# A change to a kernel

A Trainium2 kernel in Tile for eight cores. Each change is traced through the code before it is run; then its result is given, and at the end why.

## The inputs

From the reference program:

~~~python
D_MODEL = 2048
BATCH = 1
SEQ = 256
DEPTH = 1
PLE_DIM = 256
HGRN_HEADS = 8
HGRN_HEAD_DIM = 128
HGRN_WIDTH = HGRN_HEADS * HGRN_HEAD_DIM
HGRN_CHUNK = 64
MOBA_HEADS = 8
MOBA_HEAD_DIM = 128
MOBA_WIDTH = MOBA_HEADS * MOBA_HEAD_DIM
MOBA_BLOCK = 256
MOBA_TOPK = 3
MOBA_QBLOCK = 64
ROPE_THETA = 10000.0
N_GROUPS = 4
EXPERTS_PER_GROUP = 8
N_EXPERTS = N_GROUPS * EXPERTS_PER_GROUP
TOPK_IN_GROUP = 2
D_EXPERT = 512
MOE_ROW_BLOCK = 128
IN_COLS = 4 * HGRN_WIDTH + 3 * MOBA_WIDTH + 2 * D_MODEL
EPS = 1e-6
NEG_INF = -1e30
kernel_name = "hybrid_hgrn2_moba_hmoe_block"
_drawn_inputs = setup_float32
def setup_float32(seed: int = 0) -> dict:
    key = jax.random.key(0)
    ks = jax.random.split(key, 20)
    f32 = jnp.float32
    nrm = lambda k, shape, s: jax.random.normal(k, shape, f32) * s
    gain = lambda k, shape: 1.0 + 0.02 * jax.random.normal(k, shape, f32)
    return {
        "x": nrm(ks[0], (BATCH, SEQ, D_MODEL), 1.0),
        "p": nrm(ks[1], (DEPTH, BATCH, SEQ, PLE_DIM), 1.0),
        "norm_mix_g": gain(ks[2], (DEPTH, D_MODEL)),
        "w_in": nrm(ks[3], (DEPTH, D_MODEL, IN_COLS), D_MODEL ** -0.5),
        "hgrn_lb_raw": nrm(ks[4], (DEPTH + 1, HGRN_WIDTH), 0.5),
        "hgrn_norm_g": gain(ks[5], (DEPTH, HGRN_HEAD_DIM)),
        "w_up_hgrn": nrm(ks[6], (DEPTH, HGRN_WIDTH, D_MODEL), HGRN_WIDTH ** -0.5),
        "w_up_moba": nrm(ks[7], (DEPTH, MOBA_WIDTH, D_MODEL), MOBA_WIDTH ** -0.5),
        "w_out": nrm(ks[8], (DEPTH, D_MODEL, D_MODEL), D_MODEL ** -0.5),
        "norm_ffn_g": gain(ks[9], (DEPTH, D_MODEL)),
        "w_router_group": nrm(ks[10], (DEPTH, D_MODEL, N_GROUPS), D_MODEL ** -0.5),
        "w_router_expert": nrm(ks[11], (DEPTH, D_MODEL, N_EXPERTS), D_MODEL ** -0.5),
        "w_exp_gate": nrm(ks[12], (DEPTH, N_EXPERTS, D_MODEL, D_EXPERT), D_MODEL ** -0.5),
        "w_exp_up": nrm(ks[13], (DEPTH, N_EXPERTS, D_MODEL, D_EXPERT), D_MODEL ** -0.5),
        "w_exp_down": nrm(ks[14], (DEPTH, N_EXPERTS, D_EXPERT, D_MODEL), D_EXPERT ** -0.5),
        "norm_ple_g": gain(ks[15], (DEPTH, D_MODEL)),
        "w_ple_gate": nrm(ks[16], (DEPTH, D_MODEL, D_MODEL), D_MODEL ** -0.5),
        "w_ple_proj": nrm(ks[17], (DEPTH, PLE_DIM, D_MODEL), PLE_DIM ** -0.5),
        "norm_final_g": gain(ks[18], (D_MODEL,)),
    }
def setup_float32(seed=0):
    import zlib
    import numpy as np
    out = dict(_drawn_inputs(seed))
    spreads = {}
    factors = {'hgrn_norm_g': 3.319, 'norm_ple_g': 49.601, 'norm_final_g': 8.09, 'norm_ffn_g': 2.817}
    for name, (base, spread) in spreads.items():
        noise = np.random.default_rng([zlib.crc32(name.encode()), seed]).standard_normal(out[name].shape)
        drawn = base * np.exp(spread * noise) if base else spread * noise
        out[name] = __import__('jax').numpy.asarray(drawn.astype(out[name].dtype))
    for name, factor in factors.items():
        out[name] = (out[name] * factor).astype(out[name].dtype)
    return out
def setup_inputs():
    return {k: jnp.asarray(v).astype(jnp.bfloat16) for k, v in setup_float32(0).items()}
~~~

## The kernel

This version passes the check below. Parts that the changes do not touch are left out, as marked.

~~~python
import numpy as np
from contextlib import ExitStack
import concourse.bass as bass
import concourse.tile as tile
from concourse import mybir
from concourse.libnrt import PhysicalAddress, get_dma_mask_from_physical, logical_to_physical_core_id
BF = mybir.dt.bfloat16
H16 = mybir.dt.float16
F32 = mybir.dt.float32
U8 = mybir.dt.uint8
I8 = mybir.dt.int8
I32 = mybir.dt.int32
A = mybir.ActivationFunctionType
O = mybir.AluOpType
AX = mybir.AxisListType
ET = mybir.EngineType
ALL8 = ("core_a", "core_b", "hbm")
GROUPS = [list(range(8))]
EPS = 1e-6
RK = 2.5247633
RS = RK * RK / 256.0
D = 2048
STEP = 32
NLE = "natural_log_exp_and_others"
EXPSET = "exp_and_others"
# ... lines 26 to 42 left out
def _trig():
    inv = (10000.0 ** (-np.arange(64, dtype=np.float32) / np.float32(64))).astype(np.float32)
    ang = np.arange(256, dtype=np.float32)[None, :] * inv[:, None]
    return np.concatenate([np.cos(ang), np.sin(ang)], 1).astype(np.float16)
def kernel(tc, ins, outs):
    nc = tc.nc
    trig_d = nc.inline_tensor(_trig(), name="cst_trig")
    pid = nc.partition_id()
    V, S, G, T, SP = nc.vector, nc.scalar, nc.gpsimd, nc.tensor, nc.sync
    w_in = ins["w_in"][0]
    with ExitStack() as ctx:
# ... lines 54 to 57 left out
        def ps(shape, dt=F32):
            return pp.tile(shape, dt, name="ps", tag="ps")
        def sb(name, shape, dt=F32, tag=None, bufs=None):
            if tag is None:
                return mp.tile(shape, dt, name=name)
            return mp.tile(shape, dt, name=name, tag=tag, bufs=bufs or 1)
        def tmp(name, shape=(128, 256), dt=F32):
            return mp.tile(list(shape), dt, name=name, tag="t1", bufs=8)
        def big(name, tag, dt, pat, **kw):
            n = 4160 if dt in (BF, H16) else 2080
            t = mp.tile([128, n], dt, name=name, tag=tag)
            return t[:, 0:n - n // 65].rearrange(pat, **kw)
        dmas = []
        def wload(srcs, shape, sub=None, into=None, grain=512):
            t = wp.tile([128] + shape, BF, name="w", tag="w") if into is None else into
            dsts = [t[:]] if sub is None else sub(t)
            for d_, s_ in zip(dsts, srcs):
                n_ = d_.shape[1]
                m_ = max(1, n_ * d_.shape[2] // grain)
                for h_ in range(m_):
# ... lines 78 to 80 left out
                    if len(dmas) >= ahead:
                        tc.add_manual_dep(
                            i_.ins, dmas[-ahead].ins.name,
                            mybir.DependencyInfo(mybir.DependencyClass.Sync, mybir.DependencyReason.DATA),
                            reason="pace the weight stream",
                        )
                    dmas.append(i_)
            return t
        def allgather(stream, send, recv, pat="R p f -> S p R f", behind=None):
            with tc.collective(replica_groups=GROUPS, shared_outs=[recv], sems=1, stream=stream) as cc:
                (r,) = cc.sems
                inc = cc.remote_dma_broadcast_einops(recv, send, remote_sem=r, repeat=pat)
                if behind is not None:
                    tc.add_manual_dep(cc.last_trigger.ins, behind.ins.name,
                                      mybir.DependencyInfo(mybir.DependencyClass.NoSync, mybir.DependencyReason.SCHED_ONLY),
                                      reason="the smaller exchange first")
                cc.wait_inc(r, inc, acquire=[recv])
            return cc.last_trigger
        def alltoall(stream, send, recv):
            with tc.collective(replica_groups=GROUPS, shared_outs=[recv], sems=1, stream=stream) as cc:
                (r_,) = cc.sems
                inc = cc.remote_dma_broadcast_einops(recv, send, remote_sem=r_, rearrange="R p S f -> S p R f")
                cc.wait_inc(r_, inc, acquire=[recv])
        def to_rank0(stream, sends, recv, sums, sums_recv):
            with tc.collective(replica_groups=GROUPS, shared_outs=[recv[:, 0], recv[:, 1], *sums_recv], sems=6, stream=stream) as cc:
                def share(a):
                    inc = cc.remote_dma_broadcast_einops(sums_recv[a], sums[a], remote_sem=cc.sems[2 + a], local_sem=cc.sems[4 + a],
                                                         repeat="R p f -> S p R f")
                    cc.wait_inc(cc.sems[2 + a], inc, acquire=[sums_recv[a]])
                share(0)
                for arm in tc.SwitchCoreId([ET.Pool], n=256):
                    rank = arm.logical % 8
                    to = logical_to_physical_core_id(arm.logical - rank, arm.node_id_4, trn_type="TRN2")
                    pa, mask = PhysicalAddress.from_phys(to), get_dma_mask_from_physical(arm.pa.phys, to)
                    for a in range(2):
                        cc.remote_dma(recv[:, a, rank, :], sends[a], remote_sem=cc.sems[a], pid=pa.pnc, routing_id=pa.rid,
                                      dma_engine_mask=mask)
                        if rank == 0:
                            n = 0
                            for k in range(8):
                                src = logical_to_physical_core_id(arm.logical + k, arm.node_id_4, trn_type="TRN2")
                                n += bin(get_dma_mask_from_physical(src, to)).count("1")
                            cc.wait_inc(cc.sems[a], n, acquire=[recv[:, a]])
                share(1)
                for a in range(2):
                    cc.wait_inc(cc.sems[4 + a], nc.gpsimd.remote_dma_broadcast_local_sem_inc, acquire_for_writing=[sums[a]],
                                block_collective=True)
        def swap(stream, send, recv):
            with tc.collective(replica_groups=GROUPS, shared_outs=[recv], sems=1, stream=stream) as cc:
                (r,) = cc.sems
                for arm in tc.SwitchCoreId([ET.Pool], n=256):
                    rank = arm.logical % 8
                    to = logical_to_physical_core_id(arm.logical - rank + (rank ^ 1), arm.node_id_4, trn_type="TRN2")
                    pa, mask = PhysicalAddress.from_phys(to), get_dma_mask_from_physical(arm.pa.phys, to)
                    cc.remote_dma(recv, send, remote_sem=r, pid=pa.pnc, routing_id=pa.rid, dma_engine_mask=mask)
                    back = get_dma_mask_from_physical(to, arm.pa.phys)
                    cc.wait_inc(r, bin(back).count("1"), acquire=[recv])
        def kp(ap):
            return ap.rearrange("(k p) c -> p k c", p=128)
        ctx.enter_context(tc.manual_schedule(engines={ET.PE, ET.Activation, ET.DVE, ET.SP}))
        x_sb = big("x_sb", "B0", BF, "p (a d) -> p a d", a=2)
        xs = ins["x"][0].rearrange("(a p) d -> p a d", p=128)
        for a in range(2):
            SP.dma_start(out=x_sb[:, a, :], in_=xs[:, a, :])
        rows = sb("rows", [19, 128], BF)
        S.dma_start(out=rows[0:16, :], in_=ins["norm_mix_g"][0].rearrange("(k p) -> k p", p=128))
        SP.dma_start(out=rows[16:17, :], in_=ins["hgrn_norm_g"][:, :])
        SP.dma_start(out=rows[17:19, :], in_=ins["hgrn_lb_raw"][:, :])
# ... lines 149 to 151 left out
        V.tensor_scalar(out=identb_[:], in0=diff[:], scalar1=0.0, scalar2=None, op0=O.is_equal)
        V.tensor_scalar(out=trib_[:], in0=diff[:], scalar1=0.0, scalar2=None, op0=O.is_gt)
# ... lines 154 to 158 left out
        V.tensor_copy(out=iota_[:], in_=tcol[:, 0:32])
        iotab = iota_[:]
        slot_i32 = sb("slot_i32", [128, 1], I32)
        V.tensor_scalar(out=slot_i32[:], in0=srow[:, 0:1], scalar1=31, scalar2=None, op0=O.bitwise_and)
        slot_i = sb("slot_i", [128, 1])
        V.tensor_copy(out=slot_i[:], in_=slot_i32[:])
        xbits = sb("xbits", [128, 128], I32, tag="t1", bufs=8)
        V.tensor_tensor(out=xbits[:], in0=srow[:], in1=tcol[:], op=O.bitwise_xor)
        xf = sb("xf", [128, 128], tag="t1", bufs=8)
        V.tensor_mul(out=xf[:], in0=xbits[:], in1=trib)
        V.tensor_scalar(out=xbits[:], in0=xf[:].bitcast(I32), scalar1=23, scalar2=None, op0=O.logical_shift_right)
        cstm = sb("cstm", [128, 8, 128], U8)
        V.tensor_copy(out=cstm[:, 0, :], in_=identb)
# ... lines 172 to 174 left out
        V.tensor_scalar(out=neg[:], in0=diff[:], scalar1=-64.0, scalar2=None, op0=O.is_equal)
        V.scalar_tensor_tensor(out=rotb, in0=diff[:], scalar=64.0, in1=neg[:], op0=O.is_equal, op1=O.subtract)
        own_, oth_, pair_ = pid % 2, (pid + 1) % 2, (pid // 2) * 256
        def pair_cols(base):
            return [wload([kp(w_in[kk * 1024:(kk + 1) * 1024, bass.ds(pair_ + base, 256)])], [8, 256], grain=1024) for kk in range(2)]
# ... lines 180 to 186 left out
        for nm, base in (("a", 7168), ("b", 9216)):
            for kk in range(2):
                w_g[nm, kk] = wload([kp(w_in[kk * 1024:(kk + 1) * 1024, bass.ds(pid * 256 + base, 256)])], [8, 256], grain=1024)
        w_uh = wload([kp(ins["w_up_hgrn"][0])], [8, 256])
        w_um = wload([kp(ins["w_up_moba"][0])], [8, 256])
# ... lines 192 to 201 left out
        G.tensor_copy(out=identf[:], in_=identb)
        identh = sb("identh", [128, 128], H16)
        G.tensor_copy(out=identh[:], in_=identb)
        ehot_ = sb("ehot", [128, 4], BF)
        G.affine_select(out=ehot_[:], in_=onesb[:, 0:4], pattern=[[-32, 4]], compare_op=O.is_ge, fill=0.0, base=0, channel_multiplier=1)
        G.affine_select(out=ehot_[:], in_=ehot_[:], pattern=[[32, 4]], compare_op=O.is_ge, fill=0.0, base=31, channel_multiplier=-1)
        ehot = ehot_[:]
        twice = sb("twice", [64, 2, 64], H16)
        G.tensor_copy(out=twice[:], in_=identb[0:64, 0:64].unsqueeze(1).to_broadcast([64, 2, 64]))
        causal = sb("causal", [128, 128])
        G.tensor_scalar(out=causal[:], in0=trib, scalar1=-1e30, scalar2=None, op0=O.mult)
# ... lines 213 to 217 left out
        S.activation(out=jk[0][:], in_=x_sb[:, 0, :], func=A.Square, accum_out=ss0[:, 0:1])
# ... lines 219 to 221 left out
        V.tensor_copy(out=par[:], in_=pr[:])
        g_mix, g_hn, lbr = par[:, 0:16], par[:, 16:17], par[:, 17:19]
        V.scalar_tensor_tensor(out=jk[1][:], in0=x_sb[:, 1, :], scalar=1.0, in1=x_sb[:, 1, :], op0=O.mult, op1=O.mult,
                               accum_out=ss0[:, 1:2])
# ... lines 226 to 238 left out
        V.tensor_sub(out=th[:], in0=lbr[:, 0:1], in1=lbr[:, 1:2])
        V.tensor_scalar(out=th[:], in0=th[:], scalar1=-80.0, scalar2=None, op0=O.max)
# ... lines 241 to 256 left out
        S.dma_start(out=rows2[0:2, :], in_=ins["norm_ple_g"][0].rearrange("(k p) -> k p", p=128))
        S.dma_start(out=rows2[2:4, :], in_=ins["norm_ffn_g"][0].rearrange("(k p) -> k p", p=128))
        gffn_b = sb("gffn_b", [128, 256], BF)
        grow = sb("grow", [1, 512], BF)
        S.dma_start(out=grow[:, 0:256], in_=ins["norm_ffn_g"][:, :])
        S.dma_start(out=grow[:, 256:512], in_=ins["norm_final_g"][:].rearrange("(a d) -> a d", a=1))
        S.dma_start(out=wr_b[:, :, 0:4], in_=kp(ins["w_router_group"][0]))
        S.dma_start(out=wr_b[:, :, 4:36], in_=kp(ins["w_router_expert"][0]))
        xo = sb("xo", [128, 2, 256], BF)
        G.tensor_copy(out=xo[:], in_=x_sb[:, :, bass.ds(pid * 256, 256)])
        S.preload_act_table_set(EXPSET)
        lb = sb("lb", [128, 1])
        V.tensor_scalar(out=lb[:], in0=th[:], scalar1=1.0, scalar2=None, op0=O.add)
        V.reciprocal(out=lb[:], in_=lb[:])
        hA = sb("hA", [128, 1])
        V.tensor_scalar(out=hA[:], in0=lb[:], scalar1=-0.5, scalar2=0.5, op0=O.mult, op1=O.add)
        hB = sb("hB", [128, 1])
        V.tensor_scalar(out=hB[:], in0=lb[:], scalar1=0.5, scalar2=0.5, op0=O.mult, op1=O.add)
        gn = sb("gn", [128, 1])
        V.tensor_scalar(out=gn[:], in0=g_hn, scalar1=0.5, scalar2=None, op0=O.mult)
        def projT(w, two, mid=None):
            p_ = ps([128, 256])
            for kt in range(16):
                T.matmul(p_[:], lhsT=w(kt), rhs=xh[:, kt, :], start=kt == 0, stop=kt == 15 and not two)
                if two:
                    T.matmul(p_[:], lhsT=w(kt), rhs=xl[:, kt, :], start=False, stop=kt == 15)
                if mid is not None:
                    mid(kt)
            return p_
        def pair_proj(w, two, blocks=(0, 1), p_=None, mid=None):
            p_ = ps([128, 512]) if p_ is None else p_
            for kt in range(16):
                for b in blocks:
                    w_ = w[kt // 8][:, kt % 8, b * 128:(b + 1) * 128]
                    o_, first, last = p_[:, b * 256:(b + 1) * 256], kt == 0 and b == blocks[0], kt == 15 and b == blocks[-1]
                    T.matmul(o_, lhsT=w_, rhs=xh[:, kt, :], start=first, stop=last and not two)
                    if two:
                        T.matmul(o_, lhsT=w_, rhs=xl[:, kt, :], start=False, stop=last)
                if kt == 7 and mid is not None:
                    mid()
            return p_
        prb = ps([128, 256])
        p_fq = pair_proj(w_fq, False, mid=lambda: T.matmul(prb[:], lhsT=onesf[:, 0:128], rhs=dg[:].rearrange("p a t -> p (a t)"),
                                                           start=True, stop=True))
        rsB = sb("rsB", [128, 256])
        V.tensor_copy(out=rsB[:], in_=prb[:])
        cosR = sb("cosR", [128, 256], tag="cosR")
        sinR = sb("sinR", [128, 256])
        def flat(t):
            return t[:].rearrange("p k t -> p (k t)")
        def mine(t):
            return flat(t)[:, bass.ds(own_ * 256, 256)]
        def theirs(t):
            return flat(t)[:, bass.ds(oth_ * 256, 256)]
        def share(stream, p_, both, recv):
            z = tmp("z_" + stream)
            V.tensor_mul(out=z[:], in0=p_[:, bass.ds(oth_ * 256, 256)], in1=rsB[:])
            swap(stream, z[:], recv[:])
            V.tensor_mul(out=mine(both), in0=p_[:, bass.ds(own_ * 256, 256)], in1=rsB[:])
# ... lines 316 to 318 left out
        def gate_z(p_, name):
            z = tmp(name)
            V.tensor_mul(out=z[:], in0=p_[:], in1=rsB[:])
            return z
        def tanh_half(z, name, out=None):
            t_ = tmp(name) if out is None else out
            S.activation(out=t_[:] if out is None else out, in_=z, func=A.Tanh, scale=0.5)
            return t_
        t_fq = sb("t_fq", [128, 2, 256], tag="x1")
        S.activation(out=mine(t_fq), in_=mine(z_fq), func=A.Tanh, scale=0.5)
        S.activation(out=theirs(t_fq), in_=r_fq[:], func=A.Tanh, scale=0.5)
        V.tensor_copy(out=theirs(z_fq), in_=r_fq[:])
        zq = z_fq[:, 1, :]
        fg = tmp("fg")
        V.tensor_scalar(out=fg[:], in0=t_fq[:, 0, :], scalar1=hA[:, 0:1], scalar2=hB[:, 0:1], op0=O.mult, op1=O.add)
        V.tensor_scalar(out=fg[:], in0=fg[:], scalar1=1e-19, scalar2=None, op0=O.max)
        kk_ = sb("kk", [128, 256], tag="kk")
        V.tensor_scalar(out=kk_[:], in0=fg[:], scalar1=-1.0, scalar2=1.0, op0=O.mult, op1=O.add)
        kk16 = sb("kk16", [128, 256], H16)
        G.tensor_copy(out=kk16[:], in_=kk_[:])
        q2 = sb("q2", [128, 256], tag="q2")
        V.scalar_tensor_tensor(out=q2[:], in0=t_fq[:, 1, :], scalar=1.0, in1=zq, op0=O.add, op1=O.mult)
        q16 = sb("q16", [128, 256], H16)
        G.tensor_copy(out=q16[:], in_=q2[:])
        S.preload_act_table_set(NLE)
        lf = tmp("lf")
        S.activation(out=lf[:], in_=fg[:], func=A.Ln)
        bb = sb("bb", [128, 256], tag="bb")
        V.tensor_tensor_scan(out=bb[:], data0=onesf[:], data1=lf[:], initial=0.0, op0=O.mult, op1=O.add)
# ... lines 348 to 369 left out
        def level(l):
            p_s = ps([128, 2, 128])
            for i in range(2):
                sl = slice(i * 128, (i + 1) * 128)
                if l < 0:
                    T.matmul(p_s[:, i, :], lhsT=kk16[:, sl], rhs=q16[:, sl], start=True, stop=True)
                else:
                    T.matmul(p_s[:, i, :], lhsT=kd[:, l, sl], rhs=qd[:, l, sl], start=True, stop=True)
            V.copy_predicated(out=acc[:], mask=cstm[:, l + 1:l + 2, :].to_broadcast([128, 2, 128]), data=p_s[:])
        def gate_proj(nm, j, two, mid=None):
            return projT(lambda kt: w_g[nm, kt // 8][:, kt % 8, j * 128:(j + 1) * 128], two, mid)
        V.tensor_mul(out=cosR[:], in0=p_tr[:, 0:256], in1=rsB[:])
        V.tensor_mul(out=sinR[:], in0=p_tr[:, 256:512], in1=rsB[:])
# ... lines 383 to 391 left out
        V.tensor_copy(out=par2[:], in_=pr2[:])
        g_ple, g_ffn = par2[:, 0:2], par2[:, 2:4]
        V.tensor_scalar(out=g_ple, in0=g_ple, scalar1=1.0 / 32.0, scalar2=None, op0=O.mult)
# ... lines 395 to 398 left out
        V.tensor_copy(out=wrs[:, :, 0:36], in_=wr[:])
        V.tensor_sub(out=wrs[:, :, 36:72], in0=wr[:], in1=wrs[:, :, 0:36])
# ... lines 401 to 403 left out
        def fold_T(g):
            pt = ps([128, 2, 2, 128], BF)
            for i in range(2):
                for j in range(2):
                    T.transpose(pt[:, i, j, :], w_o[g // 4][:, 2 * (g % 4) + i, j * 128:(j + 1) * 128], identb)
            wTs[g] = mp.tile([128, 2, 2, 128], BF, name="wT", tag="t1", bufs=8)
            S.activation(out=wTs[g][:], in_=pt[:], func=A.Copy)
        def fold(g):
            if g % 4 == 0:
                wTs["p"] = ps([128, 4, 2, 36])
            pw = wTs["p"]
            for i in range(2):
                for j in range(2):
                    for h in range(2):
                        T.matmul(pw[:, g % 4, i, :], lhsT=wTs[g][:, i, j, :], rhs=wrs[:, j, h * 36:(h + 1) * 36],
                                 start=g % 4 == 0 and i + j + h == 0, stop=g % 4 == 3 and i + j + h == 3)
            if g % 4 == 3:
                S.activation(out=sndW[:, g - 3:g + 1], in_=pw[:], func=A.Copy)
        def x_logits():
            pt = ps([128, 2, 256], BF)
            for j in range(2):
                for a in range(2):
                    T.transpose(pt[:, j, a * 128:(a + 1) * 128], xo[:, a, j * 128:(j + 1) * 128], identb)
            xoT = mp.tile([128, 2, 256], BF, name="xoT", tag="t1", bufs=8)
            S.activation(out=xoT[:], in_=pt[:], func=A.Copy, scale=2.0)
            pl = ps([36, 256])
            for j in range(2):
                for h in range(2):
                    T.matmul(pl[:], lhsT=wrs[:, j, h * 36:(h + 1) * 36], rhs=xoT[:, j, :], start=j + h == 0, stop=j + h == 2)
            S.activation(out=lgx[:], in_=pl[:], func=A.Copy)
# ... lines 434 to 454 left out
        def rope(who, out):
            ra, rb = tmp("ra"), tmp("rb")
            V.tensor_mul(out=ra[:], in0=p_kq[:, bass.ds(who * 256, 256)], in1=cosR[:])
            V.tensor_mul(out=rb[:], in0=p_r[:, bass.ds(who * 256, 256)], in1=sinR[:])
            V.tensor_add(out=out, in0=ra[:], in1=rb[:])
# ... lines 460 to 466 left out
        V.tensor_copy(out=theirs(z_vg), in_=r_vg[:])
        V.tensor_mul(out=gt["b"][:, 0, :], in0=p_gb0[:], in1=rsB[:])
        p_vh = ps([128, 2, 128])
        vh = sb("vhh", [128, 2, 128], tag="kk")
        def between(kt):
            if kt % 2 == 0 and kt < 12:
                fold_T(2 + kt // 2)
                fold(kt // 2)
            if kt == 5:
                for a in range(2):
                    T.transpose(p_vh[:, a, :], z_vg[:, 0, a * 128:(a + 1) * 128], identf[:])
                S.activation(out=vh[:], in_=p_vh[:], func=A.Copy)
# ... lines 479 to 484 left out
        V.tensor_scalar(out=og3[:], in0=zog, scalar1=-80.0, scalar2=None, op0=O.max)
        S.activation(out=og3[:], in_=og3[:], func=A.Exp, scale=-1.0)
        S.activation(out=og3[:], in_=og3[:], func=A.Ln, bias=onesf[:, 0:1])
        S.activation(out=og3[:], in_=og3[:], func=A.Exp, scale=-1.0)
# ... lines 489 to 493 left out
        V.scalar_tensor_tensor(out=og3[:], in0=og3[:], scalar=gn[:, 0:1], in1=zog, op0=O.mult, op1=O.mult)
        sc01 = sb("sc01", [128, 128])
        S.activation(out=sc01[:], in_=p_s7[:], func=A.Copy)
        rope(own_, mine(kq))
        V.tensor_copy(out=theirs(kq), in_=r_kq[:])
# ... lines 499 to 503 left out
        S.activation(out=osq[:], in_=p_o[:], func=A.Square)
        V.tensor_mul(out=gt["b"][:, 1, :], in0=p_gb1[:], in1=rsB[:])
# ... lines 506 to 508 left out
        S.activation(out=rso[:], in_=p_m[:], func=A.Ln, scale=0.25 / 128.0, bias=epsb[:, 0:1])
        S.activation(out=rso[:], in_=rso[:], func=A.Exp, scale=-0.5)
        S.preload_act_table_set(EXPSET)
        V.tensor_mul(out=rso[:], in0=rso[:], in1=og3[:])
        oh = tmp("oh")
        V.tensor_mul(out=oh[:], in0=p_o[:], in1=rso[:])
        sndH = sb("sndH8", [128, 1024], U8, tag="sndH")[:, 0:772]
        evH = mp.tile([128, 8320], U8, name="evH", tag="B3")[:, 0:8192].rearrange("p (r f) -> p r f", r=8)[:, :, 0:772]
        def parts(t):
            return t[..., 0:512].bitcast(H16), t[..., 512:768].bitcast(I8), t[..., 768:772].bitcast(F32)
        s_hi, s_lo, s_sc = parts(sndH)
        top = sb("top", [128, 1])
        V.tensor_copy(out=s_hi, in_=oh[:])
        V.tensor_reduce(out=top[:], in_=oh[:], axis=AX.X, op=O.max, apply_absolute_value=True)
        V.tensor_scalar(out=s_sc, in0=top[:], scalar1=1e-30, scalar2=2.0 ** -11 / 127.0, op0=O.max, op1=O.mult)
        V.reciprocal(out=top[:], in_=s_sc)
        rest = tmp("rest")
        V.tensor_sub(out=rest[:], in0=oh[:], in1=s_hi)
        V.tensor_scalar(out=s_lo, in0=rest[:], scalar1=top[:, 0:1], scalar2=None, op0=O.mult)
# ... lines 528 to 532 left out
        P_ = [sb("P0", [128, 128], H16), sb("P1", [128, 256], H16)]
# ... lines 534 to 561 left out
        PT = sb("PT", [128, 3, 128], H16)
# ... lines 563 to 577 left out
        def up_h(j):
            p_ = ps([128, 256])
            for i in range(2):
                for r in range(8):
                    T.matmul(p_[:], lhsT=w_uh[:, r, j * 128:(j + 1) * 128], rhs=low[:, r, :] if i else parts(evH[:, r, :])[0],
                             start=r == 0 and i == 0, stop=r == 7 and i == 1)
            return p_
        def gated(nm, j, p_):
            m_ = tmp("m" + nm)
            V.scalar_tensor_tensor(out=m_[:], in0=gt[nm][:, j, :], scalar=1.0, in1=p_[:], op0=O.add, op1=O.mult)
            return m_
        def up_m(j):
            p_ = ps([128, 256])
            for r in range(8):
                T.matmul(p_[:], lhsT=w_um[:, r, j * 128:(j + 1) * 128], rhs=evA[:, r, :], start=r == 0, stop=r == 7)
            return p_
# ... lines 594 to 596 left out
        def merge(j, ma, p_):
            m_ = gated("b", j, p_)
            V.tensor_add(out=sndM[j], in0=m_[:], in1=ma[:])
            evM.append(b0[:, 0] if j == 0 else big("evM1", "B1", H16, "p (r f) -> p r f", r=8)[:, :, 0:256])
            allgather("e2%d" % j, sndM[j], evM[j])
            V.tensor_add(out=m_[:], in0=m_[:], in1=ma[:])
            return m_
        def logits(j, m_):
            T.matmul(p_l[:], lhsT=wW[:, j * 36:(j + 1) * 36], rhs=m_[:], start=j == 0, stop=j == 1)
        ma0 = gated("a", 0, up_h(0))
        m0_ = merge(0, ma0, up_m(0))
        p_uh1 = up_h(1)
        p_ga1 = gate_proj("a", 1, True)
        wW = sb("wW", [128, 72])
        V.tensor_reduce(out=wW[:], in_=evW[:].rearrange("p r f -> p f r"), axis=AX.X, op=O.add)
        logits(0, m0_)
        tanh_half(gate_z(p_ga1, "gz")[:], "", out=gt["a"][:, 1, :])
# ... lines 614 to 620 left out
        p_gr = ps([128, 512])
        T.matmul(p_gr[:], lhsT=onesb[0:1, :], rhs=grow[:], start=True, stop=True)
        V.tensor_scalar(out=gfin_b[:], in0=p_gr[:, 256:512], scalar1=1.0 / 16.0, scalar2=None, op0=O.mult)
        V.tensor_copy(out=gffn_b[:], in_=p_gr[:, 0:256])
        p_x = [ps([128, 256]) for a in range(2)]
        def x1_mm(j, a):
            for r in range(8):
                kt = 2 * r + j
                T.matmul(p_x[a][:], lhsT=evM[j][:, r, a * 128:(a + 1) * 128], rhs=w_o[kt // 8][:, kt % 8, :],
                         start=j == 0 and r == 0, stop=j == 1 and r == 7)
# ... lines 631 to 636 left out
        for j in range(2):
            for a in range(2):
                x1_mm(j, a)
        V.tensor_reduce(out=lgo[:], in_=evR[:].rearrange("p r t -> p t r"), axis=AX.X, op=O.add)
        allgather("e3b", lgo[:], evL[:])
        for a in range(2):
            V.scalar_tensor_tensor(out=x1[:, a, :], in0=p_x[a][:], scalar=0.5, in1=xo[:, a, :], op0=O.mult, op1=O.add)
            S.activation(out=jk2[:], in_=x1[:, a, :], func=A.Square, accum_out=ss1[:, a:a + 1])
        V.tensor_mul(out=x1g[:].rearrange("p (a c) -> p a c", a=2), in0=x1[:], in1=gffn_b[:].unsqueeze(1).to_broadcast([128, 2, 256]))
# ... lines 646 to 651 left out
        gmx = sb("gmx", [128, 2, 1])
        V.reduce_max(out=gmx[:], in_=lg[:, :, 0:4], axis=AX.X)
        goh = sb("goh", [128, 2, 4])
        V.tensor_tensor(out=goh[:], in0=lg[:, :, 0:4], in1=gmx[:].to_broadcast([128, 2, 4]), op=O.is_equal)
        V.tensor_scalar(out=goh[:], in0=goh[:], scalar1=1e30, scalar2=-1e30, op0=O.mult, op1=O.add)
        em = sb("em", [128, 2, 32])
        for a in range(2):
            V.tensor_tensor(out=em[:, a, :].rearrange("p (g e) -> p g e", g=4),
                            in0=lg[:, a, 4:36].rearrange("p (g e) -> p g e", g=4),
                            in1=goh[:, a, :].unsqueeze(2).to_broadcast([128, 4, 8]), op=O.add)
        m8 = sb("m8", [128, 2, 8])
        for a in range(2):
# ... lines 664 to 666 left out
        p_c = ps([128, 2, 32])
        T.matmul(p_c[:, 0, :], lhsT=trib, rhs=selb[:, 0, :], start=True, stop=True)
        T.matmul(p_c[:, 1, :], lhsT=onesb[:], rhs=selb[:, 0, :], start=True, stop=False)
        T.matmul(p_c[:, 1, :], lhsT=trib, rhs=selb[:, 1, :], start=False, stop=True)
        sel = sb("sel", [128, 2, 32])
        V.tensor_scalar(out=sel[:], in0=selb[:], scalar1=-512.0, scalar2=512.0, op0=O.mult, op1=O.add)
        pos = sb("pos", [128, 2, 32], BF)
        V.tensor_add(out=pos[:], in0=sel[:], in1=p_c[:])
# ... lines 675 to 677 left out
        def choose(chosen, pos_):
            for h in range(2):
                for a in range(2):
                    es = slice(16 * h, 16 * h + 16)
                    V.tensor_tensor(out=chosen[:, a, :].rearrange("p (e s) -> p e s", e=32)[:, es, :],
                                    in0=iotab.unsqueeze(1).to_broadcast([128, 16, 32]),
                                    in1=pos_[:, a, es].unsqueeze(2).to_broadcast([128, 16, 32]), op=O.is_equal)
        choose(selm, pos)
        def gather(stream, chosen, send, recv):
            for h in range(2):
                for j in range(2):
                    p_g = ps([128, 512])
                    for a in range(2):
                        T.matmul(p_g[:], lhsT=x1g[:, a * 256 + j * 128:a * 256 + (j + 1) * 128],
                                 rhs=chosen[:, a, h * 512:(h + 1) * 512], start=a == 0, stop=a == 1)
                    dst, src = send[:, 4 * h:4 * h + 4, j, :], p_g[:].rearrange("p (s q) -> p s q", s=4)
                    if j == 0:
                        V.tensor_copy(out=dst, in_=src)
                    else:
                        S.activation(out=dst, in_=src, func=A.Copy)
            alltoall(stream, send.rearrange("p s j q -> p s (j q)"), recv.rearrange("p r j q -> p r (j q)"))
        xg = sb("xg", [128, 8, 2, 128], BF, tag="B4")
        gather("e3a", selm, xgs, xg[:])
# ... lines 701 to 703 left out
        most = sb("most", [128, 1])
        V.reduce_max(out=most[:], in_=p_n[:], axis=AX.X)
        most_i = sb("most_i", [128, 1], I32)
        V.tensor_copy(out=most_i[:], in_=most[:])
        S.preload_act_table_set(NLE)
        u1 = sb("u1", [128, 2, 1])
        V.tensor_reduce(out=u1[:], in_=evS1[:].rearrange("p r f -> p f r"), axis=AX.X, op=O.add)
        rs2 = sb("rs2", [128, 2, 1])
        S.activation(out=rs2[:], in_=u1[:], func=A.Ln, scale=1.0 / D, bias=epsb[:, 0:1])
# ... lines 713 to 717 left out
        ge = sb("ge", [128, 2, 4])
        for a in range(2):
            S.activation(out=ge[:, a, :], in_=gd[:, a, :], func=A.Exp, accum_out=gsum[:, a, :])
        own = sb("own", [128, 2, 5])
        V.tensor_copy(out=own[:, :, 0:4], in_=em[:, :, bass.ds(pid * 4, 4)])
        V.tensor_copy(out=own[:, :, 4:5], in_=m8[:, :, 1:2])
        V.tensor_sub(out=own[:], in0=own[:], in1=m8[:, :, 0:1].to_broadcast([128, 2, 5]))
        V.tensor_mul(out=own[:], in0=own[:], in1=rs2[:].to_broadcast([128, 2, 5]))
        eo = sb("eo", [128, 2, 5])
        S.activation(out=eo[:], in_=own[:], func=A.Exp)
        S.preload_act_table_set(EXPSET)
        den = sb("den", [128, 2, 1])
        V.scalar_tensor_tensor(out=den[:], in0=eo[:, :, 4:5], scalar=1.0, in1=gsum[:], op0=O.add, op1=O.mult)
        V.reciprocal(out=den[:], in_=den[:])
        inf5 = sb("inf5", [128, 2, 5])
        V.tensor_mul(out=inf5[:, :, 0:4], in0=eo[:, :, 0:4], in1=den[:].to_broadcast([128, 2, 4]))
        V.tensor_copy(out=inf5[:, :, 4:5], in_=rs2[:])
        selmf = sb("selmf", [128, 2, 128], tag="cosR")
        G.tensor_copy(out=selmf[:], in_=selm[:, :, bass.ds(pid * 128, 128)])
        ev6 = mp.tile([128, 2, 8, 256], BF, name="ev6", tag="B3")
        G.memset(ev6[:], 1.0)
        spare = {25: sb("wxB5", [128, 4, 512], BF, tag="B5")}
        for i, tag in enumerate(("B2", "B1", "B0")):
            two = big("wx" + tag, tag, BF, "p (h k f) -> p h k f", h=2, k=4)
            for h in range(2):
                spare[26 + 2 * i + h] = two[:, h]
        p_gate = ps([128, 512])
        p_up = ps([128, 512])
        wg_d, wu_d, wd_d = ins["w_exp_gate"][0], ins["w_exp_up"][0], ins["w_exp_down"][0]
        for kq_ in range(4):
            ch = {}
            for e in range(4):
                for nm, w_ in (("g", wg_d), ("u", wu_d)):
                    n_ = kq_ * 8 + 2 * e + (nm == "u")
                    ch[nm, e] = wload([w_[e, kq_ * 512:(kq_ + 1) * 512, :].rearrange("(k p) f -> p k f", p=128)], [4, 512],
                                      into=spare.get(n_))
            for k in range(4):
                kt = kq_ * 4 + k
                for nm, p_ in (("g", p_gate), ("u", p_up)):
                    for e in range(4):
                        T.matmul(p_[32 * e:32 * e + 32, :], lhsT=xg[:, kt // 2, kt % 2, 32 * e:32 * e + 32], rhs=ch[nm, e][:, k, :],
                                 start=kt == 0, stop=kt == 15, tile_position=(0, 32 * e))
            if kq_ == 0:
# ... lines 761 to 768 left out
        def slot_scales(p_):
# ... lines 770 to 774 left out
            ws = sb("ws", [128, 1], tag="ws")
            V.reduce_sum(out=ws[:], in_=wtmp[:], axis=AX.X)
            hrs = sb("hrs", [128, 1], tag="hrs")
            V.tensor_scalar(out=hrs[:], in0=rs_s, scalar1=0.5, scalar2=None, op0=O.mult)
# ... lines 779 to 781 left out
        def glu(p_gate, p_up, scales, tg, actT):
            hrs, wsr = scales
            S.activation(out=tg, in_=p_gate[:], func=A.Tanh, scale=hrs[:, 0:1])
            V.scalar_tensor_tensor(out=tg, in0=tg, scalar=1.0, in1=p_gate[:], op0=O.add, op1=O.mult)
            act = sb("act", [128, 512], BF, tag="kk")
            V.scalar_tensor_tensor(out=act[:], in0=p_up[:], scalar=wsr[:, 0:1], in1=tg, op0=O.mult, op1=O.mult)
            p_at = ps([128, 4, 128], BF)
            for k in range(4):
                T.transpose(p_at[:, k, :], act[:, k * 128:(k + 1) * 128], identb)
            V.tensor_copy(out=actT[:], in_=p_at[:])
# ... lines 792 to 798 left out
        def slots_T(pos_, dst):
            p_pt2 = ps([32, 256], BF)
            for a in range(2):
                T.transpose(p_pt2[:, a * 128:(a + 1) * 128], pos_[:, a, :], identb)
            posT = sb("posT", [32, 256], BF, tag="posT")
            V.tensor_copy(out=posT[:], in_=p_pt2[:])
            for r in range(8):
                p_r = ps([128, 256])
                T.matmul(p_r[:], lhsT=expand[:, 4 * r:4 * r + 4, :].rearrange("k e s -> k (e s)"), rhs=posT[:], start=True, stop=True)
                V.tensor_scalar(out=dst[:, r, :], in0=p_r[:], scalar1=slot_i[:, 0:1], scalar2=None, op0=O.is_equal)
        slots_T(pos, selT)
        most_r = nc.values_load(most_i[0:1, 0:1], engines=[ET.PE, ET.Activation, ET.DVE, ET.Pool], min_val=0, max_val=256)
        def further(rd):
            with tc.If(most_r > STEP * rd):
                pos_ = sb("pos_", [128, 2, 32], BF, tag="pos_")
                V.tensor_scalar(out=pos_[:], in0=pos[:], scalar1=-float(STEP) * rd, scalar2=None, op0=O.add)
                g2 = big("g2", "B1", BF, "p (h q) -> p h q", h=2)
                chosen = g2[:, 0, :].rearrange("p (a s) -> p a s", a=2)
                send = g2[:, 1, :].rearrange("p (s j q) -> p s j q", s=8, j=2)
                recv = sb("recv", [128, 8, 2, 128], BF, tag="B4")
                choose(chosen, pos_)
                gather("o3", chosen, send, recv[:])
                chosen_f = sb("chosen_f", [128, 2, 128], tag="cosR")
                G.tensor_copy(out=chosen_f[:], in_=chosen[:, :, bass.ds(pid * 128, 128)])
                p_ = ps([128, 5])
                for a in range(2):
                    T.matmul(p_[:], lhsT=chosen_f[:, a, :], rhs=inf5[:, a, :], start=a == 0, stop=a == 1)
                scales = slot_scales(p_)
                def load(src):
                    w = mp.tile([128, 512], BF, name="w1", tag="t1", bufs=8)
                    G.dma_start(out=w[:], in_=src)
                    return w
                pg, pu = ps([128, 512]), ps([128, 512])
                for kt in range(16):
                    for d_, p_ in ((wg_d, pg), (wu_d, pu)):
                        for e in range(4):
                            w = load(d_[e, kt * 128:(kt + 1) * 128, :])
                            T.matmul(p_[32 * e:32 * e + 32, :], lhsT=recv[:, kt // 2, kt % 2, 32 * e:32 * e + 32], rhs=w[:],
                                     start=kt == 0, stop=kt == 15, tile_position=(0, 32 * e))
                aT = sb("aT", [128, 4, 128], BF, tag="sndM0")
# ... lines 839 to 864 left out
        for n in range(4):
# ... lines 866 to 868 left out
            for e in range(4):
# ... lines 870 to 872 left out
                else:
                    wd[e] = wp.tile([128, 4, 512], BF, name="w", tag="w")
            if n == 3:
                for e, k in order:
                    wload([wd_d[e, k * 128:(k + 1) * 128, n * 512:(n + 1) * 512].unsqueeze(1)], None,
                          into=wd[e], sub=lambda t: [t[:, k:k + 1, :]])
            for e, k in order:
                for i in range(2):
# ... lines 881 to 888 left out
        w_pg = [wp.tile([128, 8, 256], BF, name="w", tag="w") for _ in range(2)]
        def load_pg(lo, hi, behind):
            i_ = SP.dma_start(out=w_pg[lo // 8][:, lo % 8:lo % 8 + hi - lo, :], in_=kp(ins["w_ple_gate"][0, lo * 128:hi * 128, :]))
            tc.add_manual_dep(i_.ins, behind.ins.name,
                              mybir.DependencyInfo(mybir.DependencyClass.Sync, mybir.DependencyReason.DATA),
                              reason="behind the exchange")
            dmas.append(i_)
# ... lines 896 to 899 left out
        for j in range(2):
            alltoall("e4%d" % j, sndY[:, j], evY[:, j])
        def rsqrt_fast(name, u):
            yi, w, s_ = sb(name + "y", [128, 1], I32), sb(name + "w", [128, 1]), sb(name + "s", [128, 1])
            y = yi[:].bitcast(F32)
            def guess():
                V.tensor_scalar(out=yi[:], in0=u[:].bitcast(I32), scalar1=-0.5, scalar2=1597319615.0, op0=O.mult, op1=O.add)
            def square():
                V.scalar_tensor_tensor(out=w[:], in0=y, scalar=u[:, 0:1], in1=y, op0=O.mult, op1=O.mult)
            def inner():
                V.scalar_tensor_tensor(out=s_[:], in0=w[:], scalar=3.26384856, in1=w[:], op0=O.subtract, op1=O.mult)
            def outer():
                V.scalar_tensor_tensor(out=y, in0=s_[:], scalar=4.78856524, in1=y, op0=O.add, op1=O.mult)
            return y, [guess, square, inner, outer]
        def keep_busy(n):
            p_w = ps([128, 256])
            for _ in range(n):
                T.matmul(p_w[:], lhsT=identb, rhs=selT[:, 0, :], start=True, stop=True)
        keep_busy(4)
        p_pt = ps([128, 2, 256], BF)
# ... lines 920 to 938 left out
        def combine(a, between=None):
            ta = slice(a * 128, (a + 1) * 128)
            for j in range(2):
# ... lines 942 to 946 left out
                made = V.scalar_tensor_tensor(out=sndP[:, a, j, :], in0=p_[:], scalar=g_ple[:, j:j + 1], in1=x1Tg[:, j, ta],
                                              op0=O.mult, op1=O.add)
                if a == 1 and j == 0:
                    load_pg(15, 16, made)
# ... lines 951 to 953 left out
        def send_pieces():
            for a, j in pieces:
                allgather("e5%d%d" % (a, j), sndP[:, a, j, :], evP[:, a, j], behind=sums_sent[0] if a == 1 else None)
            pieces.clear()
        pieces, sums_sent = [], []
        def tokens_first(a, js=(0, 1)):
            for j in js:
                if j == 0:
                    p_x2.append(ps([128, 2, 128]))
                T.transpose(p_x2[a][:, j, :], x2T[:, a, j, :], identf[:])
        def sums(a):
            p_ss = ps([128, 1])
            for j in range(2):
                T.matmul(p_ss[:], lhsT=sq[:, a, j, :], rhs=onesb[:, 0:1], start=j == 0, stop=j == 1)
            V.tensor_scalar(out=ss2[a][:], in0=p_ss[:], scalar1=RS / D, scalar2=RS * EPS / 8.0, op0=O.mult, op1=O.add)
            sums_sent.append(allgather("e5s%d" % a, ss2[a][:], evS[a][:].unsqueeze(2)))
        combine(0)
        send_pieces()
        combine(1, lambda: sums(0))
        send_pieces()
        p_zz = [ps([128, 256]) for _ in range(2)]
        def gate_z2(a, jrs):
            for j, r in jrs:
                kt = 2 * r + j
                T.matmul(p_zz[a][:], lhsT=evP[:, a, j, r, :], rhs=w_pg[kt // 8][:, kt % 8, :],
                         start=j == 0 and r == 0, stop=j == 1 and r == 7)
        def residual(a, lo=0, hi=256):
            V.tensor_add(out=hx[:, a, lo:hi], in0=p_x2[a][:].rearrange("p j c -> p (j c)")[:, lo:hi], in1=hpp[:, a, lo:hi])
        u2 = [sb("u2%d" % a, [128, 1]) for a in range(2)]
        hr, steps = zip(*[rsqrt_fast("hr%d" % a, u2[a]) for a in range(2)])
        x3 = sb("x3", [128, 2, 256], H16, tag="kr")
        snd6 = [sb("snd6%d" % a, [128, 256], BF) for a in range(2)]
        sndF = [sb("sndF%d" % a, [128, 2]) for a in range(2)]
        evF = [sb("evF%d" % a, [128, 8, 2]) for a in range(2)]
        for a in range(2):
            G.memset(sndF[a][:], RS * EPS / 8.0)
        l16 = sb("l16", [128, 1])
        G.memset(l16[:], float(np.log(RK)))
        tz = [tmp("tz", dt=H16) for _ in range(2)]
        def rms(a):
            V.tensor_reduce(out=u2[a][:], in_=evS[a][:], axis=AX.X, op=O.add)
        def finish(a, other=iter(())):
            def some(n):
                for _, step in zip(range(n), other):
                    step()
            S.activation(out=tz[a][:], in_=p_zz[a][:], func=A.Tanh, scale=hr[a])
            some(1)
            V.tensor_mul(out=tz[a][:], in0=tz[a][:], in1=hpp[:, a, :])
            some(1)
            V.tensor_add(out=x3[:, a, :], in0=tz[a][:], in1=hx[:, a, :])
            some(1)
            S.activation(out=jk2[:], in_=x3[:, a, :], func=A.Square, scale=(RS / D) ** 0.5, accum_out=sndF[a][:, 0:1])
            V.tensor_mul(out=snd6[a][:], in0=x3[:, a, :], in1=gfin_b[:])
            some(1)
        tokens_first(0)
        tokens_first(1, (0,))
        residual(0)
        gate_z2(0, [(0, r) for r in range(7)])
        rms(0)
        steps[0][0]()
        sums(1)
        for step in steps[0][1:]:
            step()
        residual(1, 0, 128)
        gate_z2(0, [(1, r) for r in range(7)] + [(0, 7), (1, 7)])
        rms(1)
        finish(0, iter(steps[1]))
        gate_z2(1, [(j, r) for j in range(2) for r in range(8)])
        tokens_first(1, (1,))
        residual(1, 128, 256)
        finish(1)
        S.preload_act_table_set(NLE)
        to_rank0("e6", [s[:] for s in snd6], ev6, [s[:] for s in sndF], [s[:] for s in evF])
        od = outs[0][0].rearrange("(a p) d -> p a d", p=128)
        ot = [sb("ot%d" % a, [128, D], BF, tag="B%d" % (4 + a)) for a in range(2)]
        d3 = [ev6[:, a] for a in range(2)]
        o3 = [ot[a][:].rearrange("p (r c) -> p r c", r=8) for a in range(2)]
        def scaled(a, lo, hi, rf, n):
            if n < 256:
                S.activation(out=o3[a][:, lo:hi, n:256], in_=d3[a][:, lo:hi, n:256], func=A.Copy, scale=rf)
            V.tensor_scalar(out=o3[a][:, lo:hi, 0:n], in0=d3[a][:, lo:hi, 0:n], scalar1=rf, scalar2=None, op0=O.mult)
            SP.dma_start(out=od[:, a, lo * 256:hi * 256], in_=ot[a][:, lo * 256:hi * 256])
        uf0 = sb("uf0", [128, 1])
        V.tensor_reduce(out=uf0[:], in_=evF[0][:], axis=AX.XY, op=O.add)
        rf0, steps = rsqrt_fast("rf", uf0)
        for step in steps:
            step()
        scaled(0, 0, 2, rf0, 256)
        scaled(0, 2, 5, rf0, 192)
        scaled(0, 5, 8, rf0, 256)
        uj = sb("uj", [128, 8, 2])
        uf1 = sb("uf1", [128, 1])
        rf1 = sb("rf1", [128, 1])
        S.activation(out=uj[:], in_=evF[1][:], func=A.Copy, accum_out=uf1[:])
        S.activation(out=rf1[:], in_=uf1[:], func=A.Ln)
        S.activation(out=rf1[:], in_=rf1[:], func=A.Exp, scale=-0.5, bias=l16[:, 0:1])
        scaled(1, 0, 2, rf1[:, 0:1], 192)
        scaled(1, 2, 5, rf1[:, 0:1], 160)
        scaled(1, 5, 8, rf1[:, 0:1], 160)
~~~

## The check

Each version is built for the chip and then run in the instruction-level simulator with its race detector on. The run must end, and the outputs must be finite and agree with the reference within bounds. A version can fail by a data race, a semaphore race, a deadlock, NaN or inf, wrong values, a read of memory that it has not written, or a refusal by the build. The simulator fills memory that was never written with NaN and refuses most reads of bytes that still belong to an earlier tile. Tile gives a tile its slot at its first write; tiles of one tag take their slots in the order in which the code first writes them, while other ready work may be reordered; a deadlock over slots is found when the kernel is built.

## Change 1, to the kernel above

~~~diff
--- before.py
+++ after.py
@@ -101,30 +101,20 @@
                 (r_,) = cc.sems
                 inc = cc.remote_dma_broadcast_einops(recv, send, remote_sem=r_, rearrange="R p S f -> S p R f")
                 cc.wait_inc(r_, inc, acquire=[recv])
-        def to_rank0(stream, sends, recv, sums, sums_recv):
-            with tc.collective(replica_groups=GROUPS, shared_outs=[recv[:, 0], recv[:, 1], *sums_recv], sems=6, stream=stream) as cc:
-                def share(a):
-                    inc = cc.remote_dma_broadcast_einops(sums_recv[a], sums[a], remote_sem=cc.sems[2 + a], local_sem=cc.sems[4 + a],
-                                                         repeat="R p f -> S p R f")
-                    cc.wait_inc(cc.sems[2 + a], inc, acquire=[sums_recv[a]])
-                share(0)
+        def to_rank0(stream, pairs):
+            with tc.collective(replica_groups=GROUPS, shared_outs=[recv for _, recv in pairs], sems=len(pairs), stream=stream) as cc:
                 for arm in tc.SwitchCoreId([ET.Pool], n=256):
                     rank = arm.logical % 8
                     to = logical_to_physical_core_id(arm.logical - rank, arm.node_id_4, trn_type="TRN2")
                     pa, mask = PhysicalAddress.from_phys(to), get_dma_mask_from_physical(arm.pa.phys, to)
-                    for a in range(2):
-                        cc.remote_dma(recv[:, a, rank, :], sends[a], remote_sem=cc.sems[a], pid=pa.pnc, routing_id=pa.rid,
-                                      dma_engine_mask=mask)
+                    for (send, recv), sem in zip(pairs, cc.sems):
+                        cc.remote_dma(recv[:, rank, :], send, remote_sem=sem, pid=pa.pnc, routing_id=pa.rid, dma_engine_mask=mask)
                         if rank == 0:
                             n = 0
                             for k in range(8):
                                 src = logical_to_physical_core_id(arm.logical + k, arm.node_id_4, trn_type="TRN2")
                                 n += bin(get_dma_mask_from_physical(src, to)).count("1")
-                            cc.wait_inc(cc.sems[a], n, acquire=[recv[:, a]])
-                share(1)
-                for a in range(2):
-                    cc.wait_inc(cc.sems[4 + a], nc.gpsimd.remote_dma_broadcast_local_sem_inc, acquire_for_writing=[sums[a]],
-                                block_collective=True)
+                            cc.wait_inc(sem, n, acquire=[recv])
         def swap(stream, send, recv):
             with tc.collective(replica_groups=GROUPS, shared_outs=[recv], sems=1, stream=stream) as cc:
                 (r,) = cc.sems
@@ -1023,7 +1013,7 @@
         residual(1, 128, 256)
         finish(1)
         S.preload_act_table_set(NLE)
-        to_rank0("e6", [s[:] for s in snd6], ev6, [s[:] for s in sndF], [s[:] for s in evF])
+        to_rank0("e6", [p for a in range(2) for p in ((sndF[a][:], evF[a][:]), (snd6[a][:], ev6[:, a]))])
         od = outs[0][0].rearrange("(a p) d -> p a d", p=128)
         ot = [sb("ot%d" % a, [128, D], BF, tag="B%d" % (4 + a)) for a in range(2)]
         d3 = [ev6[:, a] for a in range(2)]
~~~

### Trace

1. The diff, hunk by hunk.
 - Hunk 1, signature: `to_rank0(stream, pairs)` replaces five arguments. `shared_outs` becomes the `recv` of each pair, and `sems` goes from 6 to `len(pairs)`.
 - Hunk 1, removed: the nested `share(a)`, its two calls, and the closing waits on `cc.sems[4 + a]` with `acquire_for_writing=[sums[a]]`.
 - Hunk 1, changed: inside the arm, one `cc.remote_dma(recv[:, rank, :], send, ...)` per pair, with the wait under `if rank == 0`.
 - Hunk 2, the call: four pairs, in the order (sndF0, evF0), (snd60, ev6[:,0]), (sndF1, evF1), (snd61, ev6[:,1]). The SBUF tiles touched are `sndF`, `snd6`, `evF`, `ev6`. No PSUM and no new pool tag.

2. Shapes of the four sends. `evF[a]` is `[128, 8, 2]`, so `recv[:, rank, :]` is `[128, 2]`, which equals `sndF[a]`, both F32. `ev6[:, a]` is `[128, 8, 256]` BF, so the slice is `[128, 256]`, which equals `snd6[a]` in BF. First trip, rank 0: columns 0..1 of `evF[0]`. Rank 3: index 3, middle of the tile. Rank 7: index 7, the last. Indices stay in bounds, and eight senders fill eight separate slices on the receiver.

3. Semaphore arithmetic. Four pairs give `sems=4`, and `zip(pairs, cc.sems)` uses each once. Could one wait be met by another transfer's increments? Each pair has its own semaphore, and each rank sends once on it. Rank 0 forms `n` by summing mask bits from sources k = 0..7 to itself, which is the set of engines whose completions arrive. The old code used this formula for `cc.sems[a]` with one transfer per rank and semaphore, so the count per semaphore is unaltered. Ranks 1 to 7 receive nothing on these semaphores and wait for nothing. No semaphore mixing here.

4. Ordering of rank 0's loop. Rank 0 sends pair 0, waits for pair 0, sends pair 1, waits, and so on. Can this close a cycle? Once all eight have reached the collective, ranks 1 to 7 send all four without waiting on rank 0, and rank 0's own send of each pair precedes its wait. Every wait is met once all eight have reached the collective. No rank needs an answer from rank 0 in this stage, so no cycle exists.

5. The waits that left with the removed block. There were two kinds. The `cc.sems[4 + a]` waits guarded `sums[a]` for later writing. Is `sndF[a]` written after the call? Its writers are `G.memset(sndF[a][:], ...)` and the `accum_out` in `finish(a)`, both earlier; nothing later writes it. That loss is harmless. The other kind is the wait in `share(a)` with `acquire=[sums_recv[a]]`, which stood outside the `SwitchCoreId` arms and so ran on every rank.

6. What the removed broadcast delivered. The old line was `cc.remote_dma_broadcast_einops(sums_recv[a], sums[a], ..., repeat="R p f -> S p R f")`. That pattern writes every sender's `[p, f]` into slot R of every receiver S. Hence all eight cores had a full `evF[a]`. The new `remote_dma` takes `to` from `arm.logical - rank`, which is the physical id of the group's rank 0. For rank 3, logical 3 - 3 = 0; for rank 7, 7 - 7 = 0. So only core 0 receives `evF[a]` bytes.

7. Question: who writes `evF[a]` on cores 1 to 7? The tile is made by `evF = [sb("evF%d" % a, [128, 8, 2]) for a in range(2)]`, with a name of its own and no shared tag. From that line to the end everything is printed. The loop after it does `G.memset(sndF[a][:], RS * EPS / 8.0)`, which fills the sending tile, not the receiving one. No memset, copy or DMA names `evF` except the collective. On cores 1 to 7 no write arrives.

8. Is the corresponding gap closed for `ev6`? Yes: `G.memset(ev6[:], 1.0)` fills the whole `[128, 2, 8, 256]` tile earlier, so the seven cores that receive no pieces read 1.0. That line covers `ev6` only. The asymmetry is precise: one receiver has a fill and the other has none.

9. Do cores 1 to 7 read `evF`? After the collective, `V.tensor_reduce(out=uf0[:], in_=evF[0][:], axis=AX.XY, op=O.add)` is straight-line code, with no `tc.If` and no core switch. It runs on all eight cores and reads 16 F32 values per partition. On core 0 these are eight pairs from eight senders. On core 1 all 16 are bytes that were never written, which the simulator fills with NaN. `S.activation(out=uj[:], in_=evF[1][:], func=A.Copy, accum_out=uf1[:])` does the same for the second half.

10. Could the NaN be masked? `uf0` is a sum, so NaN. `guess` reads the bits as I32 and may give a finite number, but `square` multiplies by `u[:, 0:1]`, and `w`, `s_` and `y` become NaN. `scaled` multiplies `d3` (1.0 on core 1) by `rf0` and stores the result by `SP.dma_start(out=od...)`. Even if only core 0's output were compared, the read itself occurs on seven cores.

11. Remaining places. On core 0, `evF[0]` is acquired before its reduction and `ev6[:, 0]` before `scaled(0, ...)`; `evF[1]` and `ev6[:, 1]` likewise. The sends read `snd6` and `sndF` after `finish`. On that core the data path is complete.

12. Weighing. The semaphores, shapes and progress hold. The certain fault, on every schedule, is on cores 1 to 7: the reduction of `evF[0]` takes bytes that no instruction or transfer wrote. The resulting NaN in `uf0` and in the outputs is its consequence, so a report worded as NaN is the close alternative. The forecast is a failure by a read of never-written memory, first met at `uf0`'s reduction.

Verdict before the run: it reads memory that it has not written, or goes out of bounds (chance of passing: 4 in 100).

### Result

The version read memory that it had not written, or went out of bounds.

~~~text
concourse.bass_interp.WorkerFailure: Worker process crashed during simulation: 4 (exit code 1), 6 (exit code 1), 7 (exit code 1), 8 (exit code 1)
Worker 4 raised RuntimeError: Attempt to read data for sbuf tensor evF0_8919 (id: 1708) accessed memory that's uninitialized
(The other workers' errors are in this exception's `raised`, and on stderr.)
~~~

## Trying a fix

Steps 7 and 9 found it: `evF0_8919` (id 1708) is `evF[0]`, read by the `uf0` reduction; workers 4, 6, 7 and 8 are listed, worker 4's error is quoted. Both `evF` tiles need a local fill before the exchange, as `ev6` has.

~~~diff
--- before.py
+++ after.py
@@ -978,4 +978,5 @@
         for a in range(2):
             G.memset(sndF[a][:], RS * EPS / 8.0)
+            G.memset(evF[a][:], 1.0)
         l16 = sb("l16", [128, 1])
         G.memset(l16[:], float(np.log(RK)))
~~~

Each core now writes all 16 values of both `evF` tiles, so the seven non-receiving cores sum to 16 and keep the scales finite. On core 0 the fill precedes the collective that lists the tiles in `shared_outs`, as the fill of `ev6` does, so peers should write only afterwards. No tile or count is added. The remaining risk is a hidden fault in the four reordered sends and waits; it appears small. Chance of passing: 88 in 100.

The patched version passed the check.

The run confirms that filling both `evF` tiles removes the refused read and that the check finds no second fault in the four sends; a chip run was not made. The fill quiets the check: core 0 still gets its sums from the sends, and the other seven now scale their placeholders by a value made from 1.0. No part of the change is given up. The fill of `evF[1]` was not tested alone.

## Why change 1 failed

The deciding rule comes from the check: a VectorE read of SBUF bytes never written is refused. An announced count cannot supply data, since the join only pads the arms that announced less. Before the change the broadcast's push to all cores protected these reads.

On a chip rank 0's `evF` is fully written, and the other cores' outputs were already placeholders built from 1.0, so by the code only the checker objects (not run).

The trace in hindsight. Steps 6 to 9 decided it, and they hold.

Step 4 is false: "Rank 0 sends pair 0, waits for pair 0, sends pair 1, waits". Here `cc.wait_inc` without `block_collective=True` executes nothing, so all four sends follow one another and later accesses to each `recv` wait. Its conclusion of no cycle stands.

Step 3's "wait for nothing" is false for ranks 1 to 7: a dependent after the join waits for the largest arm's count, which the join pads for them.

Step 5's "so ran on every rank" is false of the wait in `share(a)`: that `cc.wait_inc` ran nowhere. It was declared for every rank, and on each rank the later accesses to `sums_recv[a]` waited.

The count of 16 values and the four semaphores hold. The result settles step 12's doubt on form: the read is refused before any NaN is reported. The patched version passed with the four pairs and their order unaltered, which bears out step 12's view that semaphores, shapes and progress hold.

To carry over. When a broadcast to all cores becomes a send to one rank, check that every read of the receive buffer which the other ranks still execute comes after some write on that rank, because a padded semaphore count brings no data.
